# A change to a kernel

A Trainium2 kernel in raw Bass. Each change is traced through the code before it is run; then its result is given, and at the end why.

## The inputs

From the reference program:

~~~python
D_MODEL = 1024
BATCH = 1
SEQ = 1024
DEPTH = 2
DEC_BATCH = 8
DEC_SEQ = 1
PAST_LEN = 4096
PAGE_SIZE = 128
HEAD_DIM = 64
ROT_DIM = HEAD_DIM // 4
ROPE_THETA = 500000.0
DILATED_GROUPS = ((128, 1), (512, 4), (2048, 16))
N_GROUPS_A = len(DILATED_GROUPS)
N_HEADS_A = D_MODEL // HEAD_DIM
N_HEADS_B = D_MODEL // HEAD_DIM
N_KV_HEADS_B = 2
GQA_B = N_HEADS_B // N_KV_HEADS_B
WINDOW_B = 128
BLOCK_B = 128
D_FF = 2816
CONV_W = 3
N_MIXERS = 2
N_LAYERS_A = (DEPTH + 1) // 2
N_LAYERS_B = DEPTH // 2
ALPHA = (2.0 * DEPTH) ** 0.25
BETA = (8.0 * DEPTH) ** -0.25
LN_EPS = 1e-5
NEG_INF = -1e30
SCALE = 1.0 / math.sqrt(HEAD_DIM)
kernel_name = "hybrid_dilated_swa_sink_convffn_step"
~~~

## The kernel

This version passes the check below. Parts that the changes do not touch are left out, as marked.

~~~python
import math
from contextlib import ExitStack
import numpy as np
import concourse.bass as bass
from concourse import mybir
F32 = mybir.dt.float32
F32R = mybir.dt.float32r
ALU = mybir.AluOpType
ACT = mybir.ActivationFunctionType
AX_X = mybir.AxisListType.X
P = 128
D = 1024
SEQ = 1024
# ... lines 14 to 16 left out
HD = 64
# ... lines 18 to 23 left out
NKV_B = 2
GQA_B = NH // NKV_B
# ... lines 26 to 28 left out
SCALE = 1.0 / math.sqrt(HD)
BIG = 1e30
KT = D // P
PAIRS = NH // 2
QT = SEQ // P
FT = DFF // P
CHUNKS = ((0, 352), (352, 352), (704, T - 704))
# ... lines 36 to 38 left out
def f32(ap):
    return ap.bitcast(F32)
def need(eng, sem, count):
    if isinstance(count, int) and count <= 0:
        return
    eng.wait_ge(sem, count)
# ... lines 45 to 61 left out
def product(pe, out, w_hi, w_lo, x_hi, x_lo, first, last):
    pe.matmul(out, w_hi, x_hi, start=first, stop=False)
    pe.matmul(out, w_hi, x_lo, start=False, stop=False)
    return pe.matmul(out, w_lo, x_hi, start=False, stop=last)
# ... lines 66 to 87 left out
        def sb(name, shape, dt=F32):
            return ctx.enter_context(nc.sbuf_tensor("a_" + name, shape, dt))
        def ps(name):
            return ctx.enter_context(nc.psum_tensor("a_" + name, [P, 512], F32))
# ... lines 92 to 94 left out
        w_hi = sb("w_hi", [P, 2, KT, P], F32R)
        w_lo = sb("w_lo", [P, 2, KT, P], F32R)
        kq_hi = sb("kq_hi", [P, 2, 2, SEQ], F32R)
        kq_lo = sb("kq_lo", [P, 2, 2, SEQ], F32R)
        v_hi = sb("v_hi", [P, QT, P], F32R)
        v_lo = sb("v_lo", [P, QT, P], F32R)
        vt = sb("vt", [P, T])
        vraw = sb("vraw", [P, 512])
        cos = sb("cos", [P, T])
        sin = sb("sin", [P, T])
        mask = sb("mask", [P, 2 * P])
        mask3 = sb("mask3", [P, P])
        ident = sb("ident", [P, P])
        ev = sb("ev", [P, 2, CW])
# ... lines 109 to 111 left out
        sp = sb("sp", [P, 2, 2 * P])
        pt_hi = sb("pt_hi", [P, 4 * P], F32R)
        pt_lo = sb("pt_lo", [P, 4 * P], F32R)
# ... lines 115 to 126 left out
        gb = [ps(f"gemm{i}") for i in range(2)]
        s_bank = [ps(f"scores{i}") for i in range(2)]
        pt_bank = ps("probsT")
        pv_bank = ps("pv")
# ... lines 131 to 133 left out
        s_const, s_xin, s_xhi, s_xlo, s_sel = (sem(x) for x in ("const", "xin", "xhi", "xlo", "selr"))
        w_in = [sem("w_in0"), sem("w_in1")]
        s_whi, s_wlo, s_gemm, s_evac = (sem(x) for x in ("whi", "wlo", "gemm", "evac"))
        s_shuf, s_t1, s_t2, s_qp, s_kqhi, s_kqlo = (sem(x) for x in ("shuf", "t1", "t2", "qp", "kqhi", "kqlo"))
        kq_out = [sem("kq_out0"), sem("kq_out1")]
        s_vout, s_vtr, s_vev, s_vhi, s_vlo = (sem(x) for x in ("vout", "vtr", "vev", "vhi", "vlo"))
        s_scores, s_masked, s_probs, s_ptr, s_pthi, s_ptlo, s_pv, s_oev = (
            sem(x) for x in ("scores", "masked", "probs", "ptr", "pthi", "ptlo", "pv", "oev"))
# ... lines 142 to 218 left out
            def body(it, k):
                m = Item(it, k)
                for t in range(9):
                    if m.attends:
                        roll(it, 9 * k + t)
                    if m.attends and t == 0:
                        need(sp_e, s_evac, m.n(9, 9))
                        sp_e.dma_start(dram["vT"][m.g][span(m.p(P), P), :], vt[:, :]).then_inc(s_vout, 16)
                    if m.projects and t in (1, 4, 7):
                        c3 = t // 3 + 3
                        if not (isinstance(it, int) and m.n1(3, c3) >= NB):
                            need(sp_e, s_wlo, m.n1(3, c3 - 1))
                            load_block(m.n1(3, c3), m.parity(3, c3))
                    if m.projects and t - 1 in (0, 1, 2, 5):
                        s = t - 1
                        off, width = CHUNKS[s % 3]
                        need(sp_e, s_qp, m.n1(6, s + 1))
                        if s < 3:
                            sp_e.dma_start(dram["kT"][m.g1][span(m.p1(P), P), off:off + width],
                                           qp[:, s % 2, 0:width]).then_inc(kq_out[s % 2], 16)
                        else:
                            sp_e.dma_start(dram["q_s"][m.g1][span(m.p1(P), P), :],
                                           qp[:, s % 2, width - NS:width]).then_inc(kq_out[s % 2], 16)
                    if m.attends and m.merges and m.g == 0 and t == 2:
                        send_stats(m.p())
                    if m.attends and m.merges and m.g == 2 and t == 0:
                        store_merged(span(m.p(P, -P), P), 1 - m.set, m.p(8))
# ... lines 246 to 568 left out
def trunk(nc, x_hi, x_lo, dram, layer):
# ... lines 570 to 572 left out
    with ctx:
        def sb(name, shape, dt=F32):
            return ctx.enter_context(nc.sbuf_tensor(f"t{layer}_" + name, shape, dt))
# ... lines 576 to 582 left out
        w_hi = sb("w_hi", [P, 2, KT * P], F32R)
        w_lo = sb("w_lo", [P, 2, KT * P], F32R)
# ... lines 585 to 598 left out
        bias = sb("bias", [P, KT])
# ... lines 600 to 602 left out
        s_const, s_oin, s_ohi, s_olo, s_set = (sem(x) for x in ("const", "oin", "ohi", "olo", "set"))
# ... lines 604 to 698 left out
            def split(b, nk):
                act.wait_ge(w_in[b.mod(4)], b.div(4, 1, 16))
                need(act, s_blk, b.val(-1))
                act.copy(w_hi[:, b.mod(2), 0:nk * P], raw[:, b.mod(4), 0:nk * P]).then_inc(s_whi, 1)
# ... lines 703 to 784 left out
            def split(b, nk):
                need(pool, s_whi, b.val(1))
                pool.tensor_tensor(w_lo[:, 1, 0:nk * P], raw[:, b.mod(4), 0:nk * P],
                                   f32(w_hi[:, 1, 0:nk * P]), ALU.subtract).then_inc(s_wlo[1], 1)
# ... lines 789 to 843 left out
        def _(dve):
            def split(b, nk):
                need(dve, s_whi, b.val(1))
                dve.tensor_tensor(w_lo[:, 0, 0:nk * P], raw[:, b.mod(4), 0:nk * P],
                                  f32(w_hi[:, 0, 0:nk * P]), ALU.subtract).then_inc(s_wlo[0], 1)
# ... lines 849 to 873 left out
            def chain(c, m, i, ins):
                steps = 2 if c < NCH - 1 else 3
                ins.then_inc(s_cv, 1)
                need(dve, s_cv, m * steps + (2 * FT * c + i + 1))
            def convolve(c, m, mp):
# ... lines 879 to 885 left out
                if c == NCH - 1:
# ... lines 887 to 891 left out
                    ins = dve.scalar_tensor_tensor(out=s, in0=st(1), scalar=tap(m, 1), in1=s,
# ... lines 893 to 896 left out
                    ins = dve.scalar_tensor_tensor(out=s, in0=gbuf[:, mp, 2 + k:2 + n], scalar=tap(m, 2), in1=s,
# ... lines 898 to 901 left out
                else:
                    chain(c, m, 0, ins)
                    ins = dve.scalar_tensor_tensor(out=a, in0=gbuf[:, mp, 1:1 + k], scalar=tap(m, 1), in1=a,
# ... lines 905 to 933 left out
            def hook(l, i):
# ... lines 935 to 937 left out
                if i == 1:
                    need(dve, s_mean, l + 1)
                    mean = mean_bank[:, 0:n].unsqueeze(1).broadcast_to((P, KT, n))
                    dve.tensor_tensor(zz, zz, mean, ALU.subtract).then_inc(s_zc, 1)
                if i in (2, 3):
# ... lines 943 to 945 left out
                    dve.tensor_reduce(sums2[:, half, 0:n], sq[:, :, 0:n].rearrange("p m t -> p t m"),
                                      op=ALU.add, axis=AX_X).then_inc(s_red, 1)
                if i == 4:
                    need(dve, s_sd, l + 1)
                    dve.reciprocal(rstd[:, 0:n], rstd[:, 0:n]).then_inc(s_rstd, 1)
                    need(dve, s_rstd, l + 1)
                    dve.tensor_tensor(zz, zz, rstd[:, 0:n].unsqueeze(1).broadcast_to((P, KT, n)),
                                      ALU.mult).then_inc(s_norm, 1)
                if i == 7 and not (final and l >= NCH):
                    need(dve, s_y, KT * (l + 1))
                    dve.tensor_tensor(x_lo[:, :, off:off + n], zz, f32(x_hi[:, :, off:off + n]),
                                      ALU.subtract).then_inc(s_ln, 1)
            walk(dve, slot, hook, lambda: residual("d", NCH - 1, KT - 1))
        @block.tensor
        def _(pe):
            def slot(kind, c, m, j, b):
                off, n = CHUNKS[c]
# ... lines 963 to 966 left out
                if kind == "o":
# ... lines 968 to 971 left out
                    xh, xl = ((lambda kt, x=x: x[:, 8 * (c % 2) + kt, 0:n]) for x in (h_hi, h_lo))
                elif kind in "gu":
# ... lines 974 to 981 left out
                    xh, xl = ((lambda kt, x=x: x[:, kt, off:off + n]) for x in (x_hi, x_lo))
                else:
# ... lines 984 to 990 left out
                    xh, xl = ((lambda kt, x=x: x[:, k0 + kt, 0:n]) for x in (h_hi, h_lo))
                for kt in range(nk):
                    cols = slice(kt * P, (kt + 1) * P)
                    last = product(pe, out[:, 0:n], w_hi[:, wp, cols], w_lo[:, wp, cols], xh(kt), xl(kt),
                                   first and kt == 0, last_block and kt == nk - 1)
                last.then_inc(s_blk, 1)
            def hook(l, i):
                n = CHUNKS[l % NCH][1]
# ... lines 999 to 1011 left out
def mixer_b(nc, x_hi, x_lo, dram):
    ctx = ExitStack()
    sems = []
    with ctx:
        def sb(name, shape, dt=F32):
            return ctx.enter_context(nc.sbuf_tensor("b_" + name, shape, dt))
        def ps(name):
            return ctx.enter_context(nc.psum_tensor("b_" + name, [P, 512], F32))
        def sem(name):
            return semaphore(nc, "b_" + name, sems)
        raw = sb("raw", [P, 2, KT * P])
        w_hi = sb("w_hi", [P, 2, KT * P], F32R)
        w_lo = sb("w_lo", [P, 2, KT * P], F32R)
        k_hi = sb("k_hi", [P, NKV_B, SEQ], F32R)
        k_lo = sb("k_lo", [P, NKV_B, SEQ], F32R)
        q_hi = sb("q_hi", [P, 2, SEQ], F32R)
        q_lo = sb("q_lo", [P, 2, SEQ], F32R)
        v_hi = sb("v_hi", [P, NKV_B, QT, 2, HD], F32R)
        v_lo = sb("v_lo", [P, NKV_B, QT, 2, HD], F32R)
        vt = sb("vt", [P, T])
        vraw = sb("vraw", [P, 4, NKV_B, HD])
        cos = sb("cos", [P, T])
        sin = sb("sin", [P, T])
        mask = sb("mask", [P, 2 * P])
        ident = sb("ident", [P, P])
        ev = sb("ev", [P, 2, CW])
# ... lines 1038 to 1058 stand in the diff
        s_whi, s_wlo, s_gemm, s_evac = (sem(x) for x in ("whi", "wlo", "gemm", "evac"))
        s_shuf, s_t1, s_t2, s_qp, s_rhi, s_rlo = (sem(x) for x in ("shuf", "t1", "t2", "qp", "rhi", "rlo"))
        r_out = [sem("r_out0"), sem("r_out1")]
        s_vout, s_vtr, s_vev, s_vhi, s_vlo = (sem(x) for x in ("vout", "vtr", "vev", "vhi", "vlo"))
        (s_scores, s_masked, s_min, s_shift, s_probs, s_es, s_den, s_rden, s_normed, s_ptr, s_pthi, s_ptlo, s_pv,
         s_oev) = (sem(x) for x in ("scores", "masked", "min", "shift", "probs", "es", "den", "rden",
# ... lines 1065 to 1088 stand in the diff
        def _(sp_e):
            def load(b):
                need(sp_e, s_wlo, b - 1)
                sp_e.dma_start(raw[:, b % 2], dram["w_b"][b]).then_inc(w_in[b % 2], 16)
            def store(r):
                off, width = CHUNKS[r % 3]
                need(sp_e, s_qp, r + 1)
                if r < 6:
                    rows = slice(HD * (r // 3), HD * (r // 3) + HD)
                    sp_e.dma_start(dram["kT_b"][rows, off:off + width], qp[0:HD, r % 2, 0:width]
                                   ).then_inc(r_out[r % 2], 16)
                elif r % 3 == 2:
# ... lines 1101 to 1141 stand in the diff
                act.wait_ge(w_in[b % 2], 16 * (b // 2 + 1))
                need(act, s_gemm, 3 * (b - 1))
                act.copy(w_hi[:, b % 2], raw[:, b % 2]).then_inc(s_whi, 1)
            def evacuate(c):
                b, ch = divmod(c, 3)
# ... lines 1147 to 1158 stand in the diff
                n = min(width, SEQ - off)
# ... lines 1160 to 1219 stand in the diff
                need(pool, s_t1, r + 1)
                need(pool, s_t2, r + 1)
# ... lines 1222 to 1250 stand in the diff
            def split(b):
                need(dve, s_whi, b + 1)
                dve.tensor_tensor(w_lo[:, b % 2], raw[:, b % 2], f32(w_hi[:, b % 2]), ALU.subtract).then_inc(s_wlo, 1)
            def rotate(r):
                c = chunk_of(r)
                off, width = CHUNKS[r % 3]
                need(dve, s_evac, c + 1)
                need(dve, s_qp, r)
# ... lines 1259 to 1319 stand in the diff
                b, ch = divmod(c, 3)
# ... lines 1321 to 1387 stand in the diff
    ng = NG if layer == 0 else 1
    kc = KEYS + 1
    with ctx:
        def sb(name, shape, dt=F32):
            return ctx.enter_context(nc.sbuf_tensor(f"d{layer}_" + name, shape, dt))
        def sem(name):
            return semaphore(nc, f"d{layer}_" + name, sems)
        banks = [ctx.enter_context(nc.psum_tensor(f"d{layer}_bank{i}", [P, 512], F32)) for i in range(8)]
        RING = 6
        kp = KT if layer == 0 else 1
        vw = D if layer == 0 else P
        kb = sb("kb", [P, RING, kp, kc])
        vb = sb("vb", [P, RING, vw])
        qbd = sb("qbd", [P, ng, NS, kp, 32])
        qs = sb("qs", [P, ng, PAIRS, NS])
        ks = sb("ks", [P, ng, kp, NS])
        vs = sb("vs", [P, ng, PAIRS if layer == 0 else NKV_B, NS])
        probs = sb("probs", [P, 2, ng * kc])
        nmx = sb("nmx", [P, 2])
        den = sb("den", [P, 2])
        ts = sb("ts", [P, 2])
        es = sb("es", [P, 2])
        sink = sb("sink", [P, 1])
# ... lines 1411 to 1413 left out
        ident = sb("ident", [P, P])
        sel_b = sb("sel_b", [P, 4])
        sel_h = sb("sel_h", [P, P])
        own = sb("own", [P, PAIRS, 4])
        own_x = sb("own_x", [P, 2, PAIRS, 4])
        dn = sb("dn", [P, 2, ng, PAIRS, 4])
        pn = sb("pn", [P, ng, PAIRS, NS])
        om2 = sb("om2", [P, 2, HD])
        ot = sb("ot", [P, PAIRS, NS])
        ot2 = sb("ot2", [P, PAIRS, NS])
# ... lines 1424 to 1427 left out
        s_min, s_new, s_exp, s_es, s_norm, s_tr, s_pts, s_pv, s_om, s_dn, s_fin, s_ot, s_out = (
            sem(x) for x in ("min", "new", "exp", "es", "norm", "tr", "pts", "pv", "om", "dn", "fin", "ot", "out"))
# ... lines 1430 to 1435 left out
        def _(sp):
            if layer == 0:
                for g in range(ng):
                    sp.dma_start(qs[:, g], dram["q_s"][g].rearrange("(m p) s -> p m s", p=P)).then_inc(s_in, 16)
                    sp.dma_start(ks[:, g], dram["kT"][g].rearrange("(m p) s -> p m s", p=P)[:, :, SEQ:T]
                                 ).then_inc(s_in, 16)
                    sp.dma_start(vs[:, g], dram["vT"][g].rearrange("(m p) s -> p m s", p=P)[:, :, SEQ:T]
                                 ).then_inc(s_in, 16)
            else:
                for kv in range(NKV_B):
                    rows = slice(HD * kv, HD * kv + HD)
                    heads = dram["q_sb"][kv * GQA_B * HD:(kv + 1) * GQA_B * HD, :]
                    sp.dma_start(qs[rows, 0], heads.rearrange("(h d) s -> d h s", d=HD)).then_inc(s_in, 16)
                    for x in range(2):
                        sp.dma_start(vs[HD * x:HD * x + HD, 0, kv, :],
                                     dram["vT_b"][rows, SEQ:T]).then_inc(s_in, 16)
                sp.dma_start(ks[:, 0, 0, :], dram["kT_b"][:, SEQ:T]).then_inc(s_in, 16)
                sp.dma_start(sink[:, :], dram["sink_rows"]).then_inc(s_in, 16)
            for dst, name in ((ident[:, :], "ident"), (diag[:, :], f"diag{layer}"), (sel_b[:, :], "sel_b"),
                              (sel_h[:, :], "sel_h"), (own[:, :, :], "own"), (own_x[:, :, :, :], "own_x")):
                sp.dma_start(dst, dram[name]).then_inc(s_in, 16)
            for i, (g, b) in enumerate(units):
                need(sp, s_sc, i - RING + 1)
                sp.dma_start(kb[:, i % RING, :, 0:KEYS], dram[f"k_dec{layer}"][g * NS + b]).then_inc(k_in[i % RING], 16)
            for i, (g, b) in enumerate(vunits):
                need(sp, s_pv, i - RING + 1)
                if layer == 0:
                    src = dram[f"cache{g}"][b, 1].rearrange("(k s) f -> k s f", s=DIL[g])[:, 0, :]
                else:
                    src = dram["cache_b"][b, 1]
                sp.dma_start(vb[:, i % RING, :], src).then_inc(v_in[i % RING], 16)
            sp.wait_ge(s_ot, 1)
            sp.dma_start(dram["o_scr"].rearrange("(m p) s -> p m s", p=P)[:, :, SEQ:T], ot[:, :, :]).then_inc(s_out, 16)
            sp.wait_ge(s_out, 16)
# ... lines 1470 to 1478 left out
        def _(act):
            for half in range(2):
                act.wait_ge(s_min, half + 1)
                lo = 1 if layer else 0
                act.activation(probs[:, half, lo:], banks[half][:, lo:ng * kc], ACT.Exp, scale=-1.0,
                               bias=nmx[:, half:half + 1], accum_out=den[:, half:half + 1]).then_inc(s_exp, 1)
                if layer:
                    act.activation(es[:, half:half + 1], ts[:, half:half + 1], ACT.Exp).then_inc(s_es, 1)
# ... lines 1487 to 1491 left out
        def _(dve):
            dve.wait_ge(s_in, 16 * n_in)
            dve.wait_ge(s_z, 2)
            for g in range(ng):
                for h in range(2):
                    rows = slice(HD * h, HD * h + HD)
                    if layer == 0:
                        dst = qbd[rows, g].rearrange("r b p c -> r b (p c)")[:, :, h:h + 34 * (PAIRS - 1) + 1:34]
                    else:
                        dst = qbd[rows, 0, :, 0, GQA_B * h:GQA_B * h + GQA_B]
# ... lines 1502 to 1504 left out
            def step(ins):
# ... lines 1506 to 1508 left out
            lo = 1 if layer else 0
            for half in range(2):
# ... lines 1511 to 1513 left out
                if layer:
# ... lines 1515 to 1517 left out
                    last = dve.tensor_tensor(ts[:, col], nmx[:, col], sink[:, :], ALU.add)
# ... lines 1519 to 1533 left out
            for half in range(2):
                dve.wait_ge(s_pv, len(vunits) // 2 * (half + 1))
                for i in range(vw // 512 or 1):
                    w = min(512, vw)
                    cols = slice(512 * i, 512 * i + w)
                    src = banks[4 + 2 * half + i][:, 0:w]
                    if layer == 0:
                        last = dve.tensor_tensor(om[:, half, cols], src, diag[:, cols], ALU.mult)
# ... lines 1542 to 1551 left out
            for g in range(ng):
# ... lines 1553 to 1555 left out
                else:
                    half_p = PAIRS // NKV_B
                    for kv in range(NKV_B):
                        sl = slice(kv * half_p, (kv + 1) * half_p)
                        ins = dve.tensor_tensor(ot2[:, sl, :], pn[:, 0, sl, :],
# ... lines 1561 to 1614 left out
    for g, rows in ((2, 8), (1, 1), (0, 1), (3, 1)):
        src, dst = (dram["cache_b"], dram["roll_b"]) if g == 3 else (dram[f"cache{g}"], dram[f"roll{g}"])
        keep = dst.shape[2]
        cut = 1016 if keep == KEYS - 1 else keep
# ... lines 1619 to 1651 left out
    cos, sin = np.ones((P, T), f), np.zeros((P, T), f)
# ... lines 1653 to 1660 left out
        cos=cos, sin=sin, ident=np.eye(P, dtype=f),
        mask_a=np.concatenate([np.where(q >= i, f(0), big), cur], 1).astype(f),
        mask_b=np.concatenate([np.where(q > i, f(0), big), cur], 1).astype(f),
# ... lines 1664 to 1700 left out
    ins["bias_b"] = feature_tiles(np.concatenate([twice(bk, 0), twice(bk, 1), bv, bq]))
# ... lines 1702 to 1726 left out
    dram = {k: nc.dram_tensor(k, v.shape, F32, kind="ExternalInput").ap() for k, v in ins.items()}
# ... lines 1728 to 1747 left out
~~~

## The check

Each version is built for the chip and then run in the instruction-level simulator with its race detector on. The run must end, and the outputs must be finite and agree with the reference within bounds. A version can fail by a data race, a semaphore race, a deadlock, NaN or inf, wrong values, a read of memory that it has not written, or a refusal by the build. The simulator fills memory that was never written with NaN and refuses most reads of bytes that still belong to an earlier tile. The race detector takes semaphore waits and drains, with what follows from them, as order. Queue order serves between TensorE's matmuls and transposes, except in the row-tile case below; on another engine it does not order a compute instruction's write after an earlier compute instruction's read, whatever the distance. It also counts as data races, when nothing orders them, two engines on one PSUM bank and 32-partition quadrant, reads included; two matmuls from different row tiles of one tiling mode into one bank and quadrant; and two Pool instructions in which different Q7 cores both read or both write the same 16 partitions, the cores being counted from each operand's start partition. A wait on an engine's compute instruction covers its earlier compute instructions. Most reads of SBUF or PSUM bytes last written under another tensor's name are refused, padding included.

## Change 1, to the kernel above

~~~diff
--- before.py
+++ after.py
@@ -1038,21 +1038,21 @@
         rot = sb("rot", [P, CW])
         t2 = sb("t2", [P, CW])
         qp = sb("qp", [P, 2, CW])
-        sp = sb("sp", [P, 2, 2, 2 * P])
-        pt_hi = sb("pt_hi", [P, 4 * P], F32R)
-        pt_lo = sb("pt_lo", [P, 4 * P], F32R)
+        sp = sb("sp", [P, 3, 2, 2, 2 * P])
+        pt_hi = sb("pt_hi", [P, 2, 2, 4 * P], F32R)
+        pt_lo = sb("pt_lo", [P, 2, 2, 4 * P], F32R)
         o = sb("o", [P, 2, SEQ])
-        nm0 = sb("nm0", [P, 2, 2])
-        nm = sb("nm", [P, 2, 2])
-        ts = sb("ts", [P, 2, 2])
-        es = sb("es", [P, 2, 2])
-        den = sb("den", [P, 2, 2])
-        rden = sb("rden", [P, 2, 2])
+        nm0 = sb("nm0", [P, 3, 2, 2])
+        nm = sb("nm", [P, 3, 2, 2])
+        ts = sb("ts", [P, 3, 2, 2])
+        es = sb("es", [P, 3, 2, 2])
+        den = sb("den", [P, 3, 2, 2])
+        rden = sb("rden", [P, 3, 2, 2])
         nsink = sb("nsink", [P, NH])
         bias = sb("bias", [P, 3 + PAIRS])
-        gb = [ps(f"gemm{i}") for i in range(2)]
+        gemm_bank = ps("gemm")
         s_bank = [[ps(f"scores{i}{h}") for h in range(2)] for i in range(2)]
-        pt_bank = ps("probsT")
+        pt_bank = [ps(f"probsT{i}") for i in range(2)]
         pv_bank = ps("pv")
         s_const, s_prep = sem("const"), sem("prep")
         w_in = [sem("w_in0"), sem("w_in1")]
@@ -1065,24 +1065,33 @@
                                             "normed", "ptr", "pthi", "ptlo", "pv", "oev"))
         o_out = [sem("o_out0"), sem("o_out1")]
         NBLK = 3 + PAIRS
-        NT = PAIRS * QT
+        PER = QT // 2
+        NSTEP = PAIRS * PER
+        LEAD = 12
+        def bank_of(c):
+            return pt_bank[0] if c < LEAD and c % 2 else gemm_bank
+        def bank_free(c):
+            return c - 1 if c < LEAD else c
         def chunk_of(r):
             return r if r < 6 else r + 3
         def stores(r):
             return r < 6 or r % 3 == 2
         def stores_before(r):
             return sum(stores(x) for x in range(r % 2, r, 2))
-        def schedule(start, work, tail):
-            start()
-            for u in range(-1, NT + 1):
-                n, t = divmod(u, QT)
-                nxt = n + 1
-                step = {1: 0, 3: 1, 5: 2}.get(t)
-                mk = step if n >= 0 and nxt < PAIRS and step is not None else None
-                rt = {2: 0, 4: 1, 6: 2}.get(t)
-                rk = rt if n >= 0 and nxt < PAIRS and rt is not None else None
-                work(u, nxt, mk, rk)
-            tail()
+        def first_key(s, i):
+            return P if s % PER == 0 and i == 0 else 0
+        def projected(s):
+            n, j = divmod(s, PER)
+            return LEAD + 3 * n + j if 0 <= s and j < 3 and n + 1 < PAIRS else None
+        def rotated(s):
+            c = projected(s - 1)
+            return None if c is None else c - 3
+        def lowered(s):
+            c = projected(s - 2)
+            return None if c is None else c - 3
+        def steps(body):
+            for s in range(NSTEP + 3):
+                body(s)
         ctx.callback(clear, nc, sems)
         block = ctx.enter_context(nc.Block())
         @block.sync
@@ -1101,41 +1110,39 @@
                     n = r // 3 - 2
                     sp_e.dma_start(dram["q_sb"][n * P:(n + 1) * P, :], qp[:, r % 2, width - NS:width]
                                    ).then_inc(r_out[r % 2], 16)
-            def start():
-                load(0)
-                load(1)
-                for dst, name in ((cos, "cos"), (sin, "sin"), (mask, "mask_b"), (ident, "ident"), (bias, "bias_b")):
-                    sp_e.dma_start(dst[:, :], dram[name]).then_inc(s_const, 16)
-                sp_e.dma_start(nsink[:, :], dram["sinks"].partition_broadcast(P)).then_inc(s_const, 16)
-                load(2)
-                for r in range(3):
-                    store(r)
-                load(3)
-                for r in range(3, 6):
-                    store(r)
-                need(sp_e, s_evac, 9)
-                sp_e.dma_start(dram["vT_b"], vt[:, :]).then_inc(s_vout, 16)
-                load(4)
-                for r in range(6, 9):
-                    store(r)
-            def work(u, nxt, mk, rk):
-                n, t = divmod(u, QT)
-                if t == 0 and nxt + 4 < NBLK:
-                    load(nxt + 4)
-                if rk is not None:
-                    store(6 + 3 * nxt + rk)
-                if t == 2 and n >= 1:
+            def store_o(n):
+                need(sp_e, s_oev, PER * (n + 1))
+                sp_e.dma_start(dram["o_scr"][n * P:(n + 1) * P, 0:SEQ], o[:, n % 2, :]).then_inc(o_out[n % 2], 16)
+            load(0)
+            load(1)
+            for dst, name in ((cos, "cos"), (sin, "sin"), (mask, "mask_b"), (ident, "ident"), (bias, "bias_b")):
+                sp_e.dma_start(dst[:, :], dram[name]).then_inc(s_const, 16)
+            sp_e.dma_start(nsink[:, :], dram["sinks"].partition_broadcast(P)).then_inc(s_const, 16)
+            load(2)
+            for r in range(3):
+                store(r)
+            load(3)
+            for r in range(3, 6):
+                store(r)
+            need(sp_e, s_evac, 9)
+            sp_e.dma_start(dram["vT_b"], vt[:, :]).then_inc(s_vout, 16)
+            load(4)
+            for r in range(6, 9):
+                store(r)
+            def body(s):
+                n, j = divmod(s, PER)
+                if j == 0 and n + 5 < NBLK and s < NSTEP:
+                    load(n + 5)
+                if rotated(s) is not None:
+                    store(rotated(s))
+                if j == 3 and n >= 1:
                     store_o(n - 1)
-            def store_o(n):
-                need(sp_e, s_oev, 8 * (n + 1))
-                sp_e.dma_start(dram["o_scr"][n * P:(n + 1) * P, 0:SEQ], o[:, n % 2, :]).then_inc(o_out[n % 2], 16)
-            def tail():
-                store_o(PAIRS - 1)
-                sp_e.wait_ge(s_vout, 16)
-                for i in range(2):
-                    sp_e.wait_ge(o_out[i], 16 * PAIRS // 2)
-                    sp_e.wait_ge(r_out[i], 16 * sum(stores(x) for x in range(i, 6 + 3 * PAIRS, 2)))
-            schedule(start, work, tail)
+            steps(body)
+            store_o(PAIRS - 1)
+            sp_e.wait_ge(s_vout, 16)
+            for i in range(2):
+                sp_e.wait_ge(o_out[i], 16 * PAIRS // 2)
+                sp_e.wait_ge(r_out[i], 16 * sum(stores(x) for x in range(i, 6 + 3 * PAIRS, 2)))
         @block.scalar
         def _(act):
             def split(b):
@@ -1147,12 +1154,12 @@
                 off, width = CHUNKS[ch]
                 need(act, s_gemm, c + 1)
                 if b == 2:
-                    act.activation(vt[:, off:off + width], gb[c % 2][:, 0:width], ACT.Identity,
+                    act.activation(vt[:, off:off + width], bank_of(c)[:, 0:width], ACT.Identity,
                                    bias=bias[:, 2:3]).then_inc(s_evac, 1)
                     return
                 r = c if b < 2 else c - 3
                 need(act, s_qp, r - 1)
-                act.activation(ev[:, r % 2, 0:width], gb[c % 2][:, 0:width], ACT.Identity, bias=bias[:, b:b + 1],
+                act.activation(ev[:, r % 2, 0:width], bank_of(c)[:, 0:width], ACT.Identity, bias=bias[:, b:b + 1],
                                scale=1.0 if b < 2 else -SCALE).then_inc(s_evac, 1)
             def high(r):
                 off, width = CHUNKS[r % 3]
@@ -1160,60 +1167,70 @@
                 dst = k_hi[:, r // 3, off:off + n] if r < 6 else q_hi[:, r // 3 % 2, off:off + n]
                 need(act, s_qp, r + 1)
                 act.copy(dst, qp[:, r % 2, 0:n]).then_inc(s_rhi, 1)
-            def start():
-                split(0)
-                act.wait_ge(s_prep, 1)
-                for b in range(3):
-                    split(b + 1)
-                    for ch in range(3):
-                        evacuate(3 * b + ch)
-                        if b < 2:
-                            high(3 * b + ch)
-                split(4)
-                for u in range(2):
-                    need(act, s_vtr, u + 1)
-                    need(act, s_vlo, 2 * u)
-                    act.copy(vraw[:, :, :, :].rearrange("p a b c -> p (a b c)"), pv_bank[:, :]).then_inc(s_vev, 1)
+            def high_probs(s):
+                for i in range(2):
+                    c0 = 2 * first_key(s, i)
+                    need(act, s_ptr, 2 * s + i + 1)
+                    need(act, s_pv, 2 * s - 2)
+                    act.copy(pt_hi[:, s % 2, i, c0:], pt_bank[i][:, c0:]).then_inc(s_pthi, 1)
+            def evacuate_o(s):
+                n, j = divmod(s, PER)
+                need(act, s_pv, 2 * s + 2)
+                if j == 0:
+                    need(act, o_out[n % 2], 16 * (n // 2))
+                for h in range(2):
+                    rows = slice(64 * h, 64 * h + 64)
+                    last = act.copy(o[rows, n % 2, 2 * j * P:2 * (j + 1) * P].rearrange("p (i q) -> p i q", i=2),
+                                    pv_bank[rows, :].rearrange("p (i x q) -> p i x q", i=2, x=2)[:, :, h, :])
+                last.then_inc(s_oev, 1)
+            def exponentials(s):
+                need(act, s_min, s + 1)
+                for i in range(2):
+                    w0 = first_key(s, i)
+                    for h in range(2):
+                        act.activation(sp[:, s % 3, i, h, w0:], sp[:, s % 3, i, h, w0:], ACT.Exp,
+                                       bias=nm[:, s % 3, i, h:h + 1], scale=-1.0,
+                                       accum_out=den[:, s % 3, i, h:h + 1]).then_inc(s_probs, 1)
+                need(act, s_shift, s + 1)
+                act.activation(es[:, s % 3], ts[:, s % 3], ACT.Exp).then_inc(s_es, 1)
+            split(0)
+            act.wait_ge(s_prep, 1)
+            for b in range(3):
+                split(b + 1)
                 for ch in range(3):
-                    evacuate(9 + ch)
-                    high(6 + ch)
-            def work(u, nxt, mk, rk):
-                n, t = divmod(u, QT)
-                if 0 <= u < NT:
-                    w0 = (1 - (t > 0)) * P
-                    for h in range(2):
-                        need(act, s_min, u + 1)
-                        act.activation(sp[:, u % 2, h, w0:], sp[:, u % 2, h, w0:], ACT.Exp,
-                                       bias=nm[:, u % 2, h:h + 1], scale=-1.0,
-                                       accum_out=den[:, u % 2, h:h + 1]).then_inc(s_probs, 1)
-                    need(act, s_shift, u + 1)
-                    act.activation(es[:, u % 2, :], ts[:, u % 2, :], ACT.Exp).then_inc(s_es, 1)
-                if rk is not None:
-                    high(6 + 3 * nxt + rk)
-                if mk == 1 and nxt + 4 < NBLK:
-                    split(nxt + 4)
-                if mk is not None:
-                    evacuate(9 + 3 * nxt + mk)
-                if u >= 1:
-                    n1, t1 = divmod(u - 1, QT)
-                    need(act, s_pv, u)
-                    if t1 == 0:
-                        need(act, o_out[n1 % 2], 16 * (n1 // 2))
-                    for h in range(2):
-                        rows = slice(64 * h, 64 * h + 64)
-                        last = act.copy(o[rows, n1 % 2, t1 * P:(t1 + 1) * P], pv_bank[rows, h * P:(h + 1) * P])
-                    last.then_inc(s_oev, 1)
-                if 0 <= u < NT:
-                    c0 = (1 - (t > 0)) * 2 * P
-                    need(act, s_ptr, u + 1)
-                    act.copy(pt_hi[:, c0:], pt_bank[:, c0:]).then_inc(s_pthi, 1)
-            schedule(start, work, lambda: None)
+                    evacuate(3 * b + ch)
+                    if b < 2:
+                        high(3 * b + ch)
+            split(4)
+            evacuate(9)
+            for u in range(2):
+                need(act, s_vtr, u + 1)
+                need(act, s_vlo, 2 * u)
+                act.copy(vraw[:, :, :, :].rearrange("p a b c -> p (a b c)"), pv_bank[:, :]).then_inc(s_vev, 1)
+            high(6)
+            for c in (10, 11):
+                evacuate(c)
+                high(c - 3)
+            def body(s):
+                n, j = divmod(s, PER)
+                if 0 <= s - 2 < NSTEP:
+                    high_probs(s - 2)
+                if 0 <= s - 3:
+                    evacuate_o(s - 3)
+                if lowered(s) is not None:
+                    high(lowered(s))
+                if s < NSTEP:
+                    exponentials(s)
+                    if j == 1 and n + 5 < NBLK:
+                        split(n + 5)
+                if projected(s) is not None:
+                    evacuate(projected(s))
+            steps(body)
         @block.gpsimd
         def _(pool):
             def rotate(r):
                 c = chunk_of(r)
                 off, width = CHUNKS[r % 3]
-                n = min(width, SEQ - off)
                 need(pool, s_evac, c + 1)
                 pool.tensor_tensor(t2[:, 0:width], ev[:, r % 2, 0:width], cos[:, off:off + width],
                                    ALU.mult).then_inc(s_t2, 1)
@@ -1222,29 +1239,45 @@
                 need(pool, s_rhi, r - 1)
                 need(pool, r_out[r % 2], 16 * stores_before(r))
                 pool.tensor_tensor(qp[:, r % 2, 0:width], rot[:, 0:width], t2[:, 0:width], ALU.add).then_inc(s_qp, 1)
+            def low(r):
+                off, width = CHUNKS[r % 3]
+                n = min(width, SEQ - off)
                 need(pool, s_rhi, r + 1)
                 need(pool, s_qp, r + 1)
                 hi, lo = (k_hi[:, r // 3], k_lo[:, r // 3]) if r < 6 else (q_hi[:, r // 3 % 2], q_lo[:, r // 3 % 2])
                 pool.tensor_tensor(lo[:, off:off + n], qp[:, r % 2, 0:n], f32(hi[:, off:off + n]),
                                    ALU.subtract).then_inc(s_rlo, 1)
-            def start():
-                pool.wait_ge(s_const, 16 * 6)
-                for r in range(6):
-                    rotate(r)
-                for u in range(2):
-                    need(pool, s_vev, u + 1)
-                    for kv in range(NKV_B):
-                        src = vraw[:, :, kv, :].unsqueeze(2).broadcast_to((P, 4, 2, HD))
-                        hi, lo = v_hi[:, kv, 4 * u:4 * u + 4], v_lo[:, kv, 4 * u:4 * u + 4]
-                        pool.tensor_copy(hi, src).then_inc(s_vhi, 1)
-                        need(pool, s_vhi, 2 * u + kv + 1)
-                        pool.tensor_tensor(lo, src, f32(hi), ALU.subtract).then_inc(s_vlo, 1)
-                for r in range(6, 9):
-                    rotate(r)
-            def work(u, nxt, mk, rk):
-                if rk is not None:
-                    rotate(6 + 3 * nxt + rk)
-            schedule(start, work, lambda: None)
+            def normalise(s):
+                need(pool, s_rden, s + 1)
+                for i in range(2):
+                    w0 = first_key(s, i)
+                    for h in range(2):
+                        need(pool, s_probs, 4 * s + 2 * i + h + 1)
+                        pool.tensor_scalar(sp[:, s % 3, i, h, w0:], sp[:, s % 3, i, h, w0:],
+                                           rden[:, s % 3, i, h:h + 1], None, ALU.mult).then_inc(s_normed, 1)
+            pool.wait_ge(s_const, 16 * 6)
+            for r in range(7):
+                rotate(r)
+                low(r)
+            for u in range(2):
+                need(pool, s_vev, u + 1)
+                for kv in range(NKV_B):
+                    src = vraw[:, :, kv, :].unsqueeze(2).broadcast_to((P, 4, 2, HD))
+                    hi, lo = v_hi[:, kv, 4 * u:4 * u + 4], v_lo[:, kv, 4 * u:4 * u + 4]
+                    pool.tensor_copy(hi, src).then_inc(s_vhi, 1)
+                    need(pool, s_vhi, 2 * u + kv + 1)
+                    pool.tensor_tensor(lo, src, f32(hi), ALU.subtract).then_inc(s_vlo, 1)
+            for r in (7, 8):
+                rotate(r)
+                low(r)
+            def body(s):
+                if 0 <= s - 1 < NSTEP:
+                    normalise(s - 1)
+                if lowered(s) is not None:
+                    low(lowered(s))
+                if rotated(s) is not None:
+                    rotate(rotated(s))
+            steps(body)
         @block.vector
         def _(dve):
             swap = [i ^ (ROT // 2) if i < ROT else i for i in range(32)]
@@ -1259,61 +1292,59 @@
                 dve.stream_shuffle(rot[:, 0:width], ev[:, r % 2, 0:width], mask=swap).then_inc(s_shuf, 1)
                 need(dve, s_shuf, r + 1)
                 dve.tensor_tensor(rot[:, 0:width], rot[:, 0:width], sin[:, off:off + width], ALU.mult).then_inc(s_t1, 1)
-            def start():
-                dve.wait_ge(s_const, 16 * 6)
-                dve.tensor_scalar(nsink[:, :], nsink[:, :], -1.0, None, ALU.mult)
-                dve.tensor_scalar(bias[:, 3:], bias[:, 3:], -SCALE, None, ALU.mult).then_inc(s_prep, 1)
-                split(0)
-                for b in range(3):
-                    split(b + 1)
-                    for ch in range(3):
-                        if b < 2:
-                            rotate(3 * b + ch)
-                split(4)
-                for r in range(6, 9):
-                    rotate(r)
-            def mask_scores(u):
-                n, t = divmod(u, QT)
-                w0 = (1 - (t > 0)) * P
-                for h in range(2):
-                    need(dve, s_scores, 2 * u + h + 1)
-                    if h == 0:
-                        need(dve, s_ptr, u - 1)
-                    dve.tensor_tensor_reduce(out=sp[:, u % 2, h, w0:], in0=s_bank[u % 2][h][:, w0:2 * P],
-                                             in1=mask[:, w0:], scale=1.0, scalar=3.0e38, op0=ALU.add, op1=ALU.min,
-                                             accum_out=nm0[:, u % 2, h:h + 1]).then_inc(s_masked, 1)
-                need(dve, s_masked, 2 * u + 2)
-                sink = nsink[:, 2 * n:2 * n + 2]
-                dve.tensor_tensor(nm[:, u % 2, :], nm0[:, u % 2, :], sink, ALU.min).then_inc(s_min, 1)
-                need(dve, s_min, u + 1)
-                dve.tensor_tensor(ts[:, u % 2, :], nm[:, u % 2, :], sink, ALU.subtract).then_inc(s_shift, 1)
-            def normalise(u):
-                n, t = divmod(u, QT)
-                w0 = (1 - (t > 0)) * P
-                need(dve, s_probs, 2 * u + 2)
-                need(dve, s_es, u + 1)
-                dve.tensor_tensor(den[:, u % 2, :], den[:, u % 2, :], es[:, u % 2, :], ALU.add).then_inc(s_den, 1)
-                need(dve, s_den, u + 1)
-                dve.reciprocal(rden[:, u % 2, :], den[:, u % 2, :]).then_inc(s_rden, 1)
-                need(dve, s_rden, u + 1)
-                for h in range(2):
-                    dve.tensor_scalar(sp[:, u % 2, h, w0:], sp[:, u % 2, h, w0:], rden[:, u % 2, h:h + 1], None,
-                                      ALU.mult).then_inc(s_normed, 1)
-            def work(u, nxt, mk, rk):
-                if u + 1 < NT:
-                    mask_scores(u + 1)
-                if 0 <= u < NT:
-                    normalise(u)
-                if rk is not None:
-                    rotate(6 + 3 * nxt + rk)
-                if mk == 1 and nxt + 4 < NBLK:
-                    split(nxt + 4)
-                if 0 <= u < NT:
-                    c0 = (1 - (u % QT > 0)) * 2 * P
-                    need(dve, s_pthi, u + 1)
-                    dve.tensor_tensor(pt_lo[:, c0:], pt_bank[:, c0:], f32(pt_hi[:, c0:]), ALU.subtract
-                                      ).then_inc(s_ptlo, 1)
-            schedule(start, work, lambda: None)
+            def mask_scores(s):
+                n, j = divmod(s, PER)
+                need(dve, s_ptr, 2 * (s - 2))
+                for i in range(2):
+                    w0 = first_key(s, i)
+                    for h in range(2):
+                        need(dve, s_scores, 4 * s + 2 * i + h + 1)
+                        dve.tensor_tensor_reduce(out=sp[:, s % 3, i, h, w0:],
+                                                 in0=s_bank[s % 2][h][:, 2 * P * i + w0:2 * P * (i + 1)],
+                                                 in1=mask[:, w0:], scale=1.0, scalar=3.0e38, op0=ALU.add, op1=ALU.min,
+                                                 accum_out=nm0[:, s % 3, i, h:h + 1]).then_inc(s_masked, 1)
+                need(dve, s_masked, 4 * s + 4)
+                sink = nsink[:, 2 * n:2 * n + 2].unsqueeze(1).broadcast_to((P, 2, 2))
+                dve.tensor_tensor(nm[:, s % 3], nm0[:, s % 3], sink, ALU.min).then_inc(s_min, 1)
+                need(dve, s_min, s + 1)
+                dve.tensor_tensor(ts[:, s % 3], nm[:, s % 3], sink, ALU.subtract).then_inc(s_shift, 1)
+            def invert(s):
+                need(dve, s_probs, 4 * s + 4)
+                need(dve, s_es, s + 1)
+                dve.tensor_tensor(den[:, s % 3], den[:, s % 3], es[:, s % 3], ALU.add).then_inc(s_den, 1)
+                need(dve, s_den, s + 1)
+                dve.reciprocal(rden[:, s % 3], den[:, s % 3]).then_inc(s_rden, 1)
+            def low_probs(s):
+                for i in range(2):
+                    c0 = 2 * first_key(s, i)
+                    need(dve, s_pthi, 2 * s + i + 1)
+                    dve.tensor_tensor(pt_lo[:, s % 2, i, c0:], pt_bank[i][:, c0:], f32(pt_hi[:, s % 2, i, c0:]),
+                                      ALU.subtract).then_inc(s_ptlo, 1)
+            dve.wait_ge(s_const, 16 * 6)
+            dve.tensor_scalar(nsink[:, :], nsink[:, :], -1.0, None, ALU.mult)
+            dve.tensor_scalar(bias[:, 3:], bias[:, 3:], -SCALE, None, ALU.mult).then_inc(s_prep, 1)
+            split(0)
+            for b in range(3):
+                split(b + 1)
+                for ch in range(3):
+                    if b < 2:
+                        rotate(3 * b + ch)
+            split(4)
+            for r in range(6, 9):
+                rotate(r)
+            def body(s):
+                n, j = divmod(s, PER)
+                if s < NSTEP:
+                    mask_scores(s)
+                if 0 <= s - 1 < NSTEP:
+                    invert(s - 1)
+                if 0 <= s - 2 < NSTEP:
+                    low_probs(s - 2)
+                if rotated(s) is not None:
+                    rotate(rotated(s))
+                if s < NSTEP and j == 1 and n + 5 < NBLK:
+                    split(n + 5)
+            steps(body)
         @block.tensor
         def _(pe):
             def chunk(c):
@@ -1321,67 +1352,76 @@
                 off, width = CHUNKS[ch]
                 if ch == 0:
                     need(pe, s_wlo, b + 1)
-                need(pe, s_evac, c - 1)
+                need(pe, s_evac, bank_free(c))
                 for kt in range(KT):
                     cols = slice(kt * P, (kt + 1) * P)
-                    last = product(pe, gb[c % 2][:, 0:width], w_hi[:, b % 2, cols], w_lo[:, b % 2, cols],
+                    last = product(pe, bank_of(c)[:, 0:width], w_hi[:, b % 2, cols], w_lo[:, b % 2, cols],
                                    x_hi[:, kt, off:off + width], x_lo[:, kt, off:off + width], kt == 0, kt == KT - 1)
                 last.then_inc(s_gemm, 1)
-            def start():
-                for c in range(9):
-                    chunk(c)
-                pe.wait_ge(s_const, 16 * 6)
-                for u in range(2):
-                    need(pe, s_evac, 9)
-                    need(pe, s_vev, u)
-                    for i in range(4):
-                        j = 4 * u + i
-                        last = pe.transpose(pv_bank[:, i * P:(i + 1) * P], vt[:, j * P:(j + 1) * P], ident[:, :])
-                    last.then_inc(s_vtr, 1)
-                for c in range(9, 12):
-                    chunk(c)
-            def scores(u):
-                n, t = divmod(u, QT)
-                nb = 1 if t > 0 else 0
-                w0 = (1 - nb) * P
-                if t == 0:
-                    need(pe, s_rlo, 6 + 3 * (n + 1))
-                need(pe, s_masked, 2 * (u - 1))
-                for h in range(2):
-                    rows = slice(64 * h, 64 * h + 64)
-                    qc, kc = slice(t * P, (t + 1) * P), slice((t - nb) * P, (t + 1) * P)
-                    kv = 2 * n // GQA_B
-                    product(pe, s_bank[u % 2][h][:, w0:2 * P], q_hi[rows, n % 2, qc], q_lo[rows, n % 2, qc],
-                            k_hi[rows, kv, kc], k_lo[rows, kv, kc], True, True).then_inc(s_scores, 1)
-            def work(u, nxt, mk, rk):
-                n, t = divmod(u, QT)
-                if u + 1 < NT:
-                    scores(u + 1)
-                if mk is not None:
-                    chunk(9 + 3 * nxt + mk)
-                if u >= 1:
-                    n1, t1 = divmod(u - 1, QT)
-                    need(pe, s_ptlo, u)
-                    need(pe, s_oev, u - 1)
-                    if u == 1:
-                        need(pe, s_vlo, 4)
-                    nb, kv = (1 if t1 > 0 else 0), 2 * n1 // GQA_B
-                    for b in range(1 - nb, 2):
-                        kt = t1 - 1 + b
-                        cols = slice(b * 2 * P, (b + 1) * 2 * P)
-                        last = product(pe, pv_bank[:, 0:2 * P], v_hi[:, kv, kt].rearrange("p x d -> p (x d)"),
-                                       v_lo[:, kv, kt].rearrange("p x d -> p (x d)"),
-                                       pt_hi[:, cols], pt_lo[:, cols], b == 1 - nb, b == 1)
-                    last.then_inc(s_pv, 1)
-                if 0 <= u < NT:
-                    need(pe, s_normed, 2 * u + 2)
-                    need(pe, s_ptlo, u)
-                    for b in range(1 - (t > 0), 2):
+            def scores(s):
+                n, j = divmod(s, PER)
+                kv = 2 * n // GQA_B
+                need(pe, s_rlo, 6 + 3 * n + (1, 2, 3, 3)[j])
+                need(pe, s_masked, 4 * (s - 1))
+                for i in range(2):
+                    t, w0 = 2 * j + i, first_key(s, i)
+                    for h in range(2):
+                        rows = slice(64 * h, 64 * h + 64)
+                        qc, kc = slice(t * P, (t + 1) * P), slice((t - 1) * P + w0, (t + 1) * P)
+                        product(pe, s_bank[s % 2][h][:, 2 * P * i + w0:2 * P * (i + 1)],
+                                q_hi[rows, n % 2, qc], q_lo[rows, n % 2, qc],
+                                k_hi[rows, kv, kc], k_lo[rows, kv, kc], True, True).then_inc(s_scores, 1)
+            def transpose_probs(s):
+                for i in range(2):
+                    need(pe, s_normed, 4 * s + 2 * i + 2)
+                    need(pe, s_ptlo, 2 * (s - 1) + i + 1)
+                    if s == 0:
+                        need(pe, s_evac, LEAD)
+                    for b in range(first_key(s, i) // P, 2):
                         for h in range(2):
                             c = (2 * b + h) * P
-                            last = pe.transpose(pt_bank[:, c:c + P], sp[:, u % 2, h, b * P:(b + 1) * P], ident[:, :])
+                            last = pe.transpose(pt_bank[i][:, c:c + P], sp[:, s % 3, i, h, b * P:(b + 1) * P],
+                                                ident[:, :])
                     last.then_inc(s_ptr, 1)
-            schedule(start, work, lambda: None)
+            def weigh_values(s):
+                n, j = divmod(s, PER)
+                kv = 2 * n // GQA_B
+                need(pe, s_oev, s)
+                if s == 0:
+                    need(pe, s_vlo, 4)
+                for i in range(2):
+                    need(pe, s_ptlo, 2 * s + i + 1)
+                    b0 = first_key(s, i) // P
+                    for b in range(b0, 2):
+                        kt = 2 * j + i - 1 + b
+                        cols = slice(b * 2 * P, (b + 1) * 2 * P)
+                        last = product(pe, pv_bank[:, 2 * P * i:2 * P * (i + 1)],
+                                       v_hi[:, kv, kt].rearrange("p x d -> p (x d)"),
+                                       v_lo[:, kv, kt].rearrange("p x d -> p (x d)"),
+                                       pt_hi[:, s % 2, i, cols], pt_lo[:, s % 2, i, cols], b == b0, b == 1)
+                    last.then_inc(s_pv, 1)
+            for c in range(10):
+                chunk(c)
+            pe.wait_ge(s_const, 16 * 6)
+            for u in range(2):
+                need(pe, s_evac, 9)
+                need(pe, s_vev, u)
+                for i in range(4):
+                    j = 4 * u + i
+                    last = pe.transpose(pv_bank[:, i * P:(i + 1) * P], vt[:, j * P:(j + 1) * P], ident[:, :])
+                last.then_inc(s_vtr, 1)
+            for c in (10, 11):
+                chunk(c)
+            def body(s):
+                if s < NSTEP:
+                    scores(s)
+                if 0 <= s - 2 < NSTEP:
+                    transpose_probs(s - 2)
+                if 0 <= s - 3:
+                    weigh_values(s - 3)
+                if projected(s) is not None:
+                    chunk(projected(s))
+            steps(body)
 def decode(nc, dram, layer):
     ctx = ExitStack()
     sems = []
~~~

### Trace

**Step 1, the hunks.**
- Buffers: `sp` and the statistics `nm0`, `nm`, `ts`, `es`, `den`, `rden` get three slots. `pt_hi`/`pt_lo` become `[P, 2, 2, 4*P]`. `gb[2]` becomes one `gemm_bank`, and `pt_bank` becomes two banks.
- Schedule helpers: `PER`=4, `NSTEP`=32, `LEAD`=12, `bank_of`, `bank_free`, `first_key`, `projected`, `rotated`, `lowered`, `steps`.
- Sync: prologue unrolled, with loads and stores placed by step.
- Scalar: prologue reordered (`evacuate(9)`, the `vraw` loop, `high(6)`, then chunks 10 and 11). The body runs `high_probs`, `evacuate_o`, `high`, `exponentials`, `split`, `evacuate`.
- Pool: `rotate` is split into `rotate` and `low`, `normalise` arrives from Vector, and the prologue does seven rotations before the V work.
- Vector: two tiles per step, `invert`, `low_probs`.
- Tensor: ten chunks, V transposes, chunks 10 and 11, then scores, transposes, PV and projection.

**Step 2, space.** PSUM: 1 gemm + 4 scores + 2 probsT + 1 pv = 8 banks, exactly the eight that exist. SBUF grows by 8192 bytes (`sp`) plus 12288 (`pt_hi` and `pt_lo`) plus about 100. With T = 1032, `x_hi`/`x_lo` at 66048 bytes and CW = 352, the listed tensors sum to about 201.5 KB of about 212,800 bytes, so roughly 11 KB remains. T, CW and the `x` shapes come from lines not printed, but nothing printed points to an overflow.

**Step 3, does the shared gemm bank get overwritten early?** For c < 12, even chunks use `gemm_bank` and odd ones `pt_bank[0]`. `need(pe, s_evac, bank_free(c))` asks for c-1, meaning chunks 0..c-2 are evacuated: c=2 waits 1, c=9 waits 8, c=11 waits 10. For c=12 the wait is 12 and for c=32 it is 32, so the preceding chunk has left the single bank. `transpose_probs(0)` waits `s_evac` 12, which clears chunk 11 from `pt_bank[0]`. Every reuse has its wait.

**Step 4, prologue weights.** Scalar `split(b)` waits `s_gemm` 3(b-1): `split(3)` waits 6, `split(4)` waits 9. PE's chunks 0..8 need `s_wlo` up to 3, and chunk 9 needs `s_wlo` 4, given by Vector `split(3)` after `s_whi` 4. Sync `load(4)` waits `s_wlo` 3. It stands after `store(5)` and the `vt` store, which need `s_qp` 6 and `s_evac` 9. Both are reached from the first six rotations and the V evacuation, so this part advances.

**Step 5, first six rotations.** On Pool, `rotate(r)` waits `s_evac`, `s_t1` and `s_t2`, writes `qp` and increments `s_qp`. Then `low(r)` has `need(pool, s_rhi, r + 1)`. On Scalar, `evacuate(3*b+ch)` is followed at once by `high(3*b+ch)` for b < 2, where `need(act, s_qp, r + 1)` is met by Pool's rotation. After r=5: `s_qp`=6, `s_rhi`=6, `s_rlo`=6. The engines alternate without trouble.

**Step 6, can the prologue pass r=6 and the V copies?** Pool's loop is now `for r in range(7): rotate(r); low(r)`, so r=6 runs before the `vraw` loop. `rotate(6)` uses `chunk_of(6)`=9 and waits `s_evac` 10. Scalar issues `evacuate(9)` before its V loop, with `need(act, s_qp, r - 1)` = 5 met. Vector's `rotate(6)` waits `s_evac` 10 and `s_qp` 6, then supplies `s_t1` 7. The add waits `s_rhi` 5 and the `qp` store of r=4; both happen. `s_qp` becomes 7.

Then `low(6)` executes `need(pool, s_rhi, r + 1)`, asking for 7. The only increment of `s_rhi` is in Scalar's `high`, and 6 have been given. The seventh is `high(6)`.

Scalar's order after `evacuate(9)` is:
`for u in range(2): need(act, s_vtr, u + 1); need(act, s_vlo, 2 * u); act.copy(vraw...)`, and only afterwards `high(6)`.

- u=0: `s_vtr` 1 comes from PE, and `need(..., 0)` returns without a wait. The copy runs, `s_vev`=1.
- PE sees `s_vev` 1 and transposes the second four tiles, `s_vtr`=2.
- u=1: `s_vtr` 2 is met. `need(act, s_vlo, 2)` asks for two low halves of V.

`s_vlo` is incremented only by Pool, in `pool.tensor_tensor(lo, src, f32(hi), ALU.subtract).then_inc(s_vlo, 1)`, inside the loop after `for r in range(7)`. Pool has not entered that loop; it stands at `low(6)` with `s_vlo`=0.

**Step 7, is there a way round the cycle?** Scalar waits for `s_vlo` ≥ 2 before `high(6)`; Pool waits for `s_rhi` ≥ 7 before any `s_vlo` increment. Both streams are written explicitly, and a wait holds everything behind it on its engine. The removed code had `for r in range(6)` before V and `for r in range(6, 9)` after, so `low(6)` did not stand ahead of the V work. No other printed line touches `s_rhi` or `s_vlo` with an increment, all lines of this mixer's prologue are printed, and timing cannot alter either order. The remaining engines follow: PE completes chunks 10 and 11 at most (chunk 11 needs `s_evac` 10, met) and then stops in `scores(0)` at `s_rlo` 7. Vector stops in `rotate(7)` at `s_evac` 11. Sync's stores r=6 and r=7 send nothing, but `store(7)` needs `s_qp` 8.

**Step 8, any race before the stall?** `ev[:, 0]` written by `evacuate(9)` was last read for r=4. The wait `s_qp` 5 covers both readers, since the add follows `s_t1` and `s_t2`. `vraw` on u=0 has no earlier user. `t2` written in `rotate(r)` follows `low(r-1)`, which waited for `s_qp` r and hence for the last read of `t2`. `qp[:, r%2]` read by `low(r-2)` precedes `rotate(r-1)`, whose increment `low(r-1)` awaits. Nothing unordered appears in the part that runs.

**Step 9, the steady part, briefly.** `mask_scores(s)` waits `s_ptr` 2(s-2), so step s-3 has left slot s%3. `high_probs(s)` waits `s_pv` 2s-2, freeing `pt_hi[s%2]`. `scores` asks `s_rlo` 6+3n+(1,2,3,3): j=1 reads queries 256..511, within the first two chunks (704), and j=2 has all three. `evacuate_o` splits 512 columns as (i x q) with 64 rows; shapes agree on both sides, and Scalar may read PSUM. `normalise` on Pool touches only SBUF, as the Trainium skill's PSUM page requires of GpSimd. No second fault shows here.

**Step 10, weighing.** The circular wait in Step 6 is certain on every schedule and falls in the prologue of `mixer_b`, ahead of all the new steady-state accesses. The remaining places checked hold. The forecast is a deadlock: Scalar before the second `vraw` copy on `s_vlo` 2, Pool in `low(6)` on `s_rhi` 7.

Verdict before the run: it deadlocks (chance of passing: 3 in 100).

### Result

The version deadlocked.

~~~text
DeadlockException: Deadlock detected!
simulate(): machine quiescent with 31 timeline(s) still parked — deadlock:
  core 0 I-22969: parked on SemWait { wait: SyncWait { sync_type: semaphore, id: 112, ant_name: Some("b_qp"), wait_mode: sem_ge_imm, wait_value: Some(8), wait_reg: None }, receive_overhead_ns: 0 }
  core 0 I-23089: parked on SemWait { wait: SyncWait { sync_type: semaphore, id: 121, ant_name: Some("b_vlo"), wait_mode: sem_ge_imm, wait_value: Some(2), wait_reg: None }, receive_overhead_ns: 8 }
  core 0 I-23806: parked on SemWait { wait: SyncWait { sync_type: semaphore, id: 113, ant_name: Some("b_rhi"), wait_mode: sem_ge_imm, wait_value: Some(7), wait_reg: None }, receive_overhead_ns: 8 }
  core 0 I-24390: parked on SemWait { wait: SyncWait { sync_type: semaphore, id: 108, ant_name: Some("b_evac"), wait_mode: sem_ge_imm, wait_value: Some(11), wait_reg: None }, receive_overhead_ns: 11 }
  core 0 I-25534: parked on SemWait { wait: SyncWait { sync_type: semaphore, id: 114, ant_name: Some("b_rlo"), wait_mode: sem_ge_imm, wait_value: Some(7), wait_reg: None }, receive_overhead_ns: 29 }
[cut]
~~~

## Trying a fix

Step 6 found it: `b_vlo` 2 parks Scalar before `high(6)`, `b_rhi` 7 parks Pool in `low(6)`; 8, 11 and `b_rlo` 7 follow. `high(6)` must precede the V copies, keeping Pool's order. Separately, `mask_scores` reads banks PE still fills for `i` = 1; it must wait.

~~~diff
--- before.py
+++ after.py
@@ -1204,9 +1204,9 @@
             split(4)
             evacuate(9)
+            high(6)
             for u in range(2):
                 need(act, s_vtr, u + 1)
                 need(act, s_vlo, 2 * u)
                 act.copy(vraw[:, :, :, :].rearrange("p a b c -> p (a b c)"), pv_bank[:, :]).then_inc(s_vev, 1)
-            high(6)
             for c in (10, 11):
                 evacuate(c)
@@ -1299,5 +1299,5 @@
                     w0 = first_key(s, i)
                     for h in range(2):
-                        need(dve, s_scores, 4 * s + 2 * i + h + 1)
+                        need(dve, s_scores, 4 * s + h + 3)
                         dve.tensor_tensor_reduce(out=sp[:, s % 3, i, h, w0:],
                                                  in0=s_bank[s % 2][h][:, 2 * P * i + w0:2 * P * (i + 1)],
~~~

`high(6)` needs only `s_qp` 7, which `rotate(6)` gives after `evacuate(9)`; `low(6)` then passes and Pool reaches V. The score wait `4 * s + h + 3` covers both products in bank `h`, and all four come without a mask from that step, so it adds no cycle. No buffer grows. The remaining risk is an unordered access in the steady part, where the other printed waits recount correctly, or a space limit in left-out lines. Chance of passing: 84 in 100.

The patched version passed the check.

The run confirms that the patched version passes the check; the patched version was not run on a chip. It does not prove the score wait needed, as no run tested either hunk alone. The patch cures the circular wait. The sentence that `high(6)` must precede the V copies asks too much: a place between the two copies also breaks the cycle, because only the second copy waits for `s_vlo`. The patch gives up two freedoms: Scalar now waits for query rotation 6 before its first `vraw` copy, and Vector can no longer mask a bank's first tile while PE still fills that bank's second.

## Why change 1 failed

The rule comes from the code: each engine's stream is in program order, and a `need` holds everything behind it, so there may be no ring of two or more engines in which each holds, behind its own wait, the increment that the next one awaits. Before the change Pool rotated only `range(6)` ahead of V, and Scalar's `high(6)` came after V as well, so the orders matched. A chip would hang too: the waits are in the program, and the Trainium skill's page on debugging hangs lists unsatisfiable semaphore waits as a cause.

The trace in hindsight. The forecast was right. Step 6 decided it, and Step 7 named the stopping points of PE, Vector and Sync, which the message confirms.

Step 2 is false in "about 100": six tensors grow from 16 to 48 bytes each, 192 bytes in all. Its total still comes to 201452 bytes, using T, CW and `x` shapes from lines not printed.

Step 9 is false in "No second fault shows here", and so is Step 10 in "The remaining places checked hold". `s_bank[s % 2][h]` holds both tiles. Vector reads tile i=0, h=0 after `s_scores` 4s+1, while PE may be writing tile i=1, h=0 into the same bank and quadrants. Nothing orders the two, so by the code this is a PSUM bank race. The failing run stopped before it, and the patched version closes it with the wait `4 * s + h + 3`, so no run showed it.

To carry over. When a prologue is reordered on several engines, list each engine's waits and increments in program order and check that no ring of two or more engines forms in which each holds, behind its own wait, the increment that the next one awaits. When two tiles come to share a PSUM bank and quadrant, check that another engine's read of the first tile is ordered against the write of the second: either the read waits for that write, as here, or the write waits for the read.
